# A change to a kernel

A Trainium2 kernel in raw Bass. Each change is traced through the code before it is run; then its result is given, and at the end why.

## The inputs

From the reference program:

~~~python
D_MODEL = 1024
BATCH = 1
SEQ = 256
DEPTH = 2
N_MIXERS = 3
N_HEADS = 8
HEAD_DIM = D_MODEL // N_HEADS
ROT_DIM = HEAD_DIM // 4
ROPE_THETA = 500000.0
MOBA_BLOCK = 256
MOBA_TOPK = 3
Q_CHUNK = 16
POOL_WINDOWS = (2, 4, 8, 16)
N_POOL_GROUPS = len(POOL_WINDOWS)
POOL_GROUP_DIM = D_MODEL // N_POOL_GROUPS
CONV_WIDTH = 3
D_FF = 4 * D_MODEL
NORM_EPS = 1e-6
NEG_INF = -1e30
CHUNK = 64
N_A_LAYERS = DEPTH // 2
N_B_LAYERS = DEPTH - N_A_LAYERS
MLA_HEADS = 8
Q_LORA = 384
KV_LORA = 256
NOPE_DIM = 128
ROPE_DIM = 64
V_DIM = 128
ROPE_THETA_2 = 10000.0
Q_BLOCK = 128
B_HEADS = 16
B_HEAD_DIM = 64
LEFT_CHUNKS = 8
BAND = (LEFT_CHUNKS + 1) * CHUNK
MAX_REL = 256
REL_TABLE = MAX_REL + CHUNK
D_FF_2 = -(-8 * D_MODEL // (3 * 256)) * 256
EPS = 1e-6
_drawn_inputs = setup_inputs
def setup_inputs(seed=0):
    out = dict(first_inputs(seed))
    for name, value in second_inputs(seed + 1).items():
        if name != "x":
            out[name + "_2"] = value
    return out
def setup_inputs(seed=0):
    import zlib
    import numpy as np
    out = dict(_drawn_inputs(seed))
    spreads = {}
    factors = {'norm_mix': 4.478, 'mla_g_q_2': 4.225, 'b_rel_table_2': 3.767}
    for name, (base, spread) in spreads.items():
        noise = np.random.default_rng([zlib.crc32(name.encode()), seed]).standard_normal(out[name].shape)
        drawn = base * np.exp(spread * noise) if base else spread * noise
        out[name] = __import__('jax').numpy.asarray(drawn.astype(out[name].dtype))
    for name, factor in factors.items():
        out[name] = (out[name] * factor).astype(out[name].dtype)
    return out
~~~

## The kernel

This version passes the check below. Parts that the changes do not touch are left out, as marked.

~~~python
from contextlib import ExitStack
import concourse.bass as bass
from concourse import mybir
F32 = mybir.dt.float32
F32R = mybir.dt.float32r
I32 = mybir.dt.int32
ALU = mybir.AluOpType
ACT = mybir.ActivationFunctionType
P = 128
T = 256
TT = T // P
D = 1024
# ... lines 13 to 15 left out
W = 2048
SLOTS = 4
HALF = 512
# ... lines 19 to 32 left out
C_IDENT = 0
# ... lines 34 to 42 left out
        first = len(CHUNKS)
# ... lines 44 to 46 left out
        first = len(CHUNKS)
# ... lines 48 to 54 left out
        first = len(CHUNKS)
# ... lines 56 to 83 left out
def place():
    ffn = {AT["ffn0"] + m for m in range(2, 3 * NF)} | {AT["ffn1"] + m for m in range(2, 3 * NF)}
    slot, prev, nth = [], [], []
    last = [-SLOTS + s for s in range(SLOTS)]
    count = [0] * SLOTS
# ... lines 89 to 96 left out
SLOT, PREV, NTH = place()
def due(cursor, w_o, h):
    return h >= 3 and PREV[cursor] < w_o + max(0, (h - 4) // 2)
ROWS = ["mix0", "mlp0", "mix1", "pool_scale", "mlp1", "final", "pre0", "lora", "post0", "fpre0",
        "fpost0", "kvsrc", "pre1", "post1", "fpre1", "fpost1"]
ROW = {name: i for i, name in enumerate(ROWS)}
ROW_SLOTS = 3
NORMS = ["mix0", "mlp0", "mix1", "mlp1", "final", "pre0", "lora", "post0", "fpre0", "fpost0",
         "kvsrc", "post1", "fpre1", "fpost1"]
NORM = {name: i for i, name in enumerate(NORMS)}
def two_blocks(nc, a, out):
    with ExitStack() as ctx:
        def sb(name, shape, dt=F32):
            return ctx.enter_context(nc.sbuf_tensor(name, shape, dt))
        def sem(name):
            return ctx.enter_context(nc.semaphore(name))
        raw = sb("raw", [P, SLOTS, W])
        whi = sb("whi", [P, SLOTS, W], F32R)
        wlo = sb("wlo", [P, SLOTS, W], F32R)
        x = sb("x", [P, TT, D])
        xs = sb("xs", [P, TT, D])
        junk = sb("junk", [P, D])
        act_hi = sb("act_hi", [P, KT, T], F32R)
        act_lo = sb("act_lo", [P, KT, T], F32R)
        rows = sb("rows", [P, ROW_SLOTS, D])
# ... lines 122 to 137 left out
        scale_row = sb("scale_row", [P, T])
# ... lines 139 to 154 left out
        V = xs
        V2 = arena[:, 2048:4096].rearrange("p (t n) -> p t n", t=TT)
        ident = const[:, C_IDENT:C_IDENT + P]
# ... lines 158 to 160 left out
        ps = ctx.enter_context(nc.psum_tensor("ps", [P, 8 * HALF], F32))
        def bank(b, lo=0, hi=HALF):
            return ps[:, b * HALF + lo:b * HALF + hi]
        w_loaded = [sem(f"w_loaded{s}") for s in range(SLOTS)]
        hi_ready = sem("hi_ready")
        lo_ready = sem("lo_ready")
        w_used = sem("w_used")
        row_loaded = [sem(f"row_loaded{s}") for s in range(ROW_SLOTS)]
        first_row_loaded = sem("first_row_loaded")
        first_half_loaded = sem("first_half_loaded")
        first_half_hi = sem("first_half_hi")
# ... lines 172 to 177 stand in the diff
        bias_loaded = [sem(f"bias_loaded{s}") for s in range(8)]
        bias_free = sem("bias_free")
        bias_edge = sem("bias_edge")
        bias_ready = sem("bias_ready")
        out_stored = sem("out_stored")
        chain = sem("chain")
        angle_ready = sem("angle_ready")
        trig_ready = sem("trig_ready")
        x_ready = sem("x_ready")
# ... lines 187 to 189 left out
        xs_ready = sem("xs_ready")
# ... lines 191 to 244 left out
        XR = {"mix0": 0, "mlp0": 1, "mix1": 2, "mlp1": 3, "final": 4, "pre0": 5, "fpre0": 6,
              "kvsrc": 7, "pre1": 7, "fpre1": 8}
        TURN = {"mix0": 0, "mlp0": 1, "mlp1": 2, "pre0": 3, "lora": 4, "fpre0": 5, "kvsrc": 6,
                "pre1": 7, "fpre1": 8}
        XSR = {"mix0": 0, "mlp0": 1, "mix1": 2, "mlp1": 3, "pre0": 4, "lora": 5, "fpre0": 6,
               "kvsrc": 7, "pre1": 8, "fpre1": 9}
        ACTN = {"mix0": 0, "mlp0": 1, "mix1": 2, "mlp1": 3, "pre0": 4, "lora": 5, "fpre0": 6,
                "kvsrc": 7, "pre1": 8, "fpre1": 9}
        ACC = {"wo": 0, "mlp0": 1, "mlp1": 2, "mwo": 3, "ffn0": 4, "bwo": 5, "ffn1": 6}
# ... lines 254 to 260 stand in the diff
            h, t = (p % 2, p // 2) if name in BY_TILES else (p // 2, p % 2)
            return h, t, slice(h * HALF, (h + 1) * HALF)
        def act_quarter(acts, name, p):
            h, t, _ = quarter(name, p)
            return acts[:, 4 * h:4 * h + 4, t * P:(t + 1) * P]
        def by_token(ap):
            return ap.rearrange("p (f t) -> p f t", t=T)
        scales_2 = scale_row[:, :].unsqueeze(1).broadcast_to([P, 2, T])
        def lora_acc(t, lo, hi):
            at = (2 * t + 1) * HALF - 352
# ... lines 271 to 275 left out
        w_qkv = a["attn_w_qkv"][0].rearrange("(h k p) (n f) -> h n p k f", h=2, p=P, f=HALF)
# ... lines 277 to 283 left out
        def source(kind, i):
            if kind == "qkv":
                return w_qkv[i % 2, QKV_ORDER[i // 2]]
            if kind == "wo":
                return two_rows(a["attn_w_o"][0])[i]
            if kind == "pool":
                return a["pool_w"][0].rearrange("g (k p) f -> p (g k) f", p=P)
            if kind == "wa":
                return two_rows(a["mla_w_a_2"][0])[i]
            if kind == "uqr":
                return a["mla_w_uq_2"][0].rearrange("(k p) (h d) -> p k h d", p=P, d=192)[:, :, :, 128:192]
            if kind == "uq":
                return a["mla_w_uq_2"][0].rearrange("(k p) (h d) -> p k h d", p=P, d=192)[:, :, 4 * i:4 * i + 4, 0:128]
            if kind == "ukv":
                return a["mla_w_ukv_2"][0].rearrange("(k p) (n f) -> n p k f", p=P, f=1024)[i]
            if kind == "mwo":
                return two_rows(a["mla_w_o_2"][0])[i]
            if kind == "kvk":
                return a["w_kv_shared_2"].rearrange("(k p) (n f) -> n p k f", p=P, f=FC)[i]
            if kind == "kvv":
                return a["w_kv_shared_2"].rearrange("(h k p) (n f) -> h n p k f", h=2, p=P, f=HALF)[i % 2, 2 + i // 2]
            if kind == "bq":
                return a["b_w_q_2"][0].rearrange("(k p) (n f) -> n p k f", p=P, f=FC)[i]
            if kind == "bwo":
                return two_rows(a["b_w_o_2"][0])[i]
            return {"up": w_up1, "down": w_down1, "gate2": w_gate2, "up2": w_up2,
                    "down2": w_down2}[kind][i[0], i[1]]
        row_source = {
            "mix0": a["norm_mix"][0:1, :], "mlp0": a["norm_mlp"][0:1, :], "mix1": a["norm_mix"][1:2, :],
# ... lines 313 to 315 left out
            "fpre0": a["ffn_pre_g_2"][0:1, :], "fpost0": a["ffn_post_g_2"][0:1, :],
            "kvsrc": a["kv_src_g_2"].rearrange("(a n) -> a n", a=1),
            "pre1": a["attn_pre_g_2"][1:2, :], "post1": a["attn_post_g_2"][1:2, :],
            "fpre1": a["ffn_pre_g_2"][1:2, :], "fpost1": a["ffn_post_g_2"][1:2, :],
# ... lines 320 to 322 left out
        for r, name in enumerate(ROWS):
            seen[r % ROW_SLOTS] += 0 if name == "mix0" else 32 if name == "lora" else 16
            ROW_LANDED[name] = seen[r % ROW_SLOTS]
        def row(name, lo=0, hi=D):
            return rows[:, ROW[name] % ROW_SLOTS, lo:hi]
        def wait_row(eng, name):
            if name == "mix0":
                eng.wait_ge(first_row_loaded, 16)
# ... lines 331 to 333 left out
        def _(sp):
            def load(c, s, src, width, freed):
                if freed is not None:
                    sp.wait_ge(lo_ready, freed)
                sp.dma_start(raw[:, s, 0:width].rearrange("p (k f) -> p k f", f=src.shape[-1]), src)\
                  .then_inc(w_loaded[s], 16)
            def load_one(c):
                kind, i, width = CHUNKS[c]
                if kind in ("uq", "uqr"):
                    s, n = SLOT[c], QL // P
                    sp.wait_ge(lo_ready, PREV[c] + 1)
                    src = source(kind, i)
                    dst = raw[:, s, 0:width].rearrange("p (k h d) -> p k h d", k=n, d=src.shape[-1])
                    for k in range(n):
                        sp.dma_start(dst[:, k], src[:, k]).then_inc(w_loaded[s], 16)
# ... lines 349 to 360 stand in the diff
                    sp.dma_start(const[:, C_CAUSAL:NCONST], a["const"][:, C_CAUSAL:NCONST])\
                      .then_inc(masks_loaded, 16)
            for layer in range(2):
                n0 = AT[f"mlp{layer}"]
                for m in range(3):
                    load_one(n0 + m)
                with sp.Fori(0, (NM - 2) // 2) as i:
                    for j in range(4):
                        c = n0 + 3 + j
                        src = w_up1[layer, i * 2 + 2 + j // 2] if j % 2 == 0 else w_down1[layer, i * 2 + 1 + j // 2]
                        sp.wait_ge(lo_ready, i * 4 + (c - 3))
                        sp.dma_start(raw[:, SLOT[c], :].rearrange("p (k f) -> p k f", f=src.shape[-1]), src)\
                          .then_inc(w_loaded[SLOT[c]], 16)
                load_one(n0 + 31)
                if layer == 0:
                    load_one(AT["pool"])
            for c in range(AT["wa"], AT["ffn0"]):
                load_one(c)
            for layer in range(2):
                n0 = AT[f"ffn{layer}"]
                for m in range(4):
                    load_one(n0 + m)
                with sp.Fori(1, NF - 1) as i:
                    for j, src in enumerate((w_down2[layer, i - 1], w_gate2[layer, i + 1], w_up2[layer, i + 1])):
                        c = n0 + 4 + j
                        sp.wait_ge(lo_ready, i * 3 + (c - 3 + 1 - 3))
                        sp.dma_start(raw[:, SLOT[c], :].rearrange("p (k f) -> p k f", f=src.shape[-1]), src)\
                          .then_inc(w_loaded[SLOT[c]], 16)
                load_one(n0 + 31)
                load_one(n0 + 32)
                if layer == 0:
                    for c in range(AT["kvk"], AT["ffn1"]):
                        load_one(c)
            for t in range(TT):
                for h in range(2):
                    sp.wait_ge(x_ready, 4 * 9 + 2 * t + h + 1)
                    cols = slice(h * HALF, (h + 1) * HALF)
                    sp.dma_start(out[0, t * P:(t + 1) * P, cols], x[:, t, cols]).then_inc(out_stored, 16)
            sp.wait_ge(out_stored, 16 * 2 * TT)
# ... lines 400 to 405 left out
        BOTH = "both token tiles"
# ... lines 407 to 417 left out
        def _(pool):
            def load_row(name):
# ... lines 420 to 423 left out
                if name == "lora":
                    pool.dma_start(rows[:, s, 0:QL], a["mla_g_q_2"][0:1, :].partition_broadcast(P)
                                 .rearrange("q a n -> q (a n)")).then_inc(row_loaded[s], 16)
                    pool.dma_start(rows[:, s, QL:QL + KVL], a["mla_g_kv_2"][0:1, :].partition_broadcast(P)
                                 .rearrange("q a n -> q (a n)")).then_inc(row_loaded[s], 16)
                else:
                    pool.dma_start(rows[:, s, :], row_source[name].partition_broadcast(P)
# ... lines 431 to 444 left out
            pool.wait_ge(hi_ready, 2)
# ... lines 446 to 460 left out
        def post_stats(act, sum_squares, root, name, done, acc):
# ... lines 462 to 464 left out
            act.wait_ge(w_used, done)
            sum_squares(name, 1, ps[:, D:2 * D], D)
            root(name, 1)
        def copy_heads(act, i):
            n = QKV_ORDER[i]
            dst = qT if n < 2 else kT
            for b in range(2):
                act.wait_ge(heads_turned, 2 * i + b + 1)
                h = 4 * (n % 2) + 2 * b
                nc.scalar.activation(dst[:, h:h + 2, :].rearrange("p h t -> p (h t)"),
                                     bank(4 + 2 * (i % 2) + b), ACT.Copy).then_inc(heads_copied, 1)
# ... lines 476 to 480 left out
        def _(act):
            cursor = [0]
# ... lines 483 to 487 left out
            def hi_part(s, width, loaded, freed):
                act.wait_ge(w_loaded[s], loaded)
                if freed is not None:
                    act.wait_ge(w_used, freed)
                nc.scalar.activation(whi[:, s, 0:width], raw[:, s, 0:width], ACT.Copy).then_inc(hi_ready, 1)
# ... lines 493 to 496 left out
            def hi_half():
                q = cursor[0]
                s, n = SLOT[q], half_done[0]
                if n == 0:
                    act.wait_ge(w_loaded[s], 16 * NTH[q])
# ... lines 502 to 504 left out
                if n:
                    ins.then_inc(hi_ready, 1)
# ... lines 507 to 517 left out
            def root(name, t, width=1):
                count = 2 if t is BOTH else 1
                act.wait_ge(var_ready, 2 * NORM[name] + (2 if t is BOTH else t + 1))
                nc.scalar.activation(norm_stat(name, t, 2, 0, width), norm_stat(name, t, 1, 0, width),
                                     ACT.Sqrt).then_inc(root_ready, count)
            def stats(name):
                for t in range(TT):
                    act.wait_ge(x_ready, x_done(name, t))
# ... lines 526 to 529 left out
            def copy_turned(name, parts=range(4)):
                for p in parts:
                    act.wait_ge(turned, 4 * TURN[name] + p + 1)
                    nc.scalar.activation(act_quarter(act_hi, name, p), bank(4 + p).rearrange("p (k t) -> p k t", t=P),
                                         ACT.Copy).then_inc(act_hi_ready, 1)
# ... lines 535 to 548 left out
            def copy_out(at, k):
                act.wait_ge(at.mixed, k + 1)
                nc.scalar.activation(act_hi[:, k, :], bank(7, 0, T), ACT.Copy).then_inc(at.o_hi, 1)
            def attention(at, w_o, fill):
                for h in range(at.heads + 3):
# ... lines 554 to 564 left out
                    if due(cursor[0], w_o, h):
# ... lines 566 to 576 left out
            def mlp_layer(f, layer):
# ... lines 578 to 583 left out
                def tail(i, first, last=False):
# ... lines 585 to 587 left out
                    nc.scalar.activation((last_hhi if last else hhi)[:, :, :].rearrange("p k t -> p (k t)"), hf, ACT.Copy)\
# ... lines 589 to 592 left out
                extra = cursor[0] - (n0 + 3)
                with act.Fori(0, (NM - 2) // 2) as n:
                    for u in range(2):
                        i = n * 2 + 1 + u
                        head(i, False)
                        for m in (3 + 2 * u + extra, 4 + 2 * u + extra):
                            c = n0 + m
                            hi_part(SLOT[c], W, n * 16 + 16 * NTH[c], n * 4 + (c - 3))
                        tail(i, False)
                cursor[0] = n0 + 31 + extra
                assert cursor[0] == n0 + 32
# ... lines 604 to 606 left out
            def ffn_layer(f):
# ... lines 608 to 613 left out
                def tail(i, first, last=False):
# ... lines 615 to 617 left out
                    nc.scalar.activation((last_hhi if last else hhi)[:, :, :].rearrange("p k t -> p (k t)"), hf, ACT.Copy)\
                        .then_inc(f.hi_done, 1)
                def part(c, n):
                    hi_part(SLOT[c], W, n * 16 + 16 * (NTH[c] - 1), n * 3 + (c - 2 - 3))
                hi_before(n0 + 1)
                assert cursor[0] == n0 + 4, (cursor[0], n0)
# ... lines 624 to 626 left out
                    part(n0 + 4, i)
                    head(i, False)
                    part(n0 + 5, i)
                    part(n0 + 6, i)
                    tail(i, False)
                cursor[0] = n0 + 31
                hi_next()
                hi_next()
                head(NF - 1, False)
# ... lines 636 to 650 stand in the diff
            nc.scalar.activation(sin[:, :, :], red[:, :, :], ACT.Sin).then_inc(trig_ready, 1)
            act.wait_ge(angle_ready, 2)
            nc.scalar.activation(cos[:, :, :], red2[:, :, :], ACT.Sin).then_inc(trig_ready, 1)
            act.wait_ge(scale_ready, 2)
            def copy_qkv(i):
                n = QKV_ORDER[i]
                hi_before(2 * i + 1)
                act.wait_ge(w_used, 2 * i + 2)
                dst = qk_tok[:, 0, n * HALF:(n + 1) * HALF] if n < 4 else V[:, 0, (n - 4) * HALF:(n - 3) * HALF]
                nc.scalar.activation(dst, bank(2 * (i % 2)), ACT.Copy, scale=norm_stat("mix0", 0, 6))\
# ... lines 661 to 673 left out
            copy_turned("mlp0")
# ... lines 675 to 678 left out
            for b in range(4):
                act.wait_ge(pooled, b + 1)
                nc.scalar.activation(act_hi[:, 2 * b:2 * b + 2, :].rearrange("p k t -> p (k t)"), bank(4 + b),
                                     ACT.Copy).then_inc(act_hi_ready, 1)
            hi_before(AT["pool"])
            copy_turned("mlp1")
# ... lines 685 to 687 left out
            copy_turned("pre0", (0, 1))
            hi_before(AT["wa"])
            stats("final")
            copy_turned("pre0", (2,))
            for t in range(TT):
                act.wait_ge(x_ready, x_done("pre0", t))
                act.wait_ge(squares, squares_after("pre0", t) - 1)
                sum_squares("pre0", t, x[:, t, :], D)
                if t == 0:
                    copy_turned("pre0", (3,))
# ... lines 698 to 703 left out
            def copy_lora(p):
# ... lines 705 to 708 left out
                nc.scalar.activation(act_hi[:, k0:k0 + n, t * P:(t + 1) * P],
                                     bank(b, 0, n * P).rearrange("p (k t) -> p k t", t=P), ACT.Copy)\
                    .then_inc(act_hi_ready, 1)
                if k1 == 6:
                    nc.scalar.activation(krT[:, t * P:(t + 1) * P], bank(b, n * P, (n + 1) * P), ACT.Copy)\
                        .then_inc(kr_copied, 1)
            def copy_q(j):
                act.wait_ge(w_used, AT["uq"] + j + 1)
                for b in range(2):
                    h = 4 * j + 2 * b
                    nc.scalar.activation(qT[:, h:h + 2, :].rearrange("p h t -> p (h t)"), bank((2, 4)[j] + b),
                                         ACT.Copy).then_inc(qn_copied, 1)
            def copy_keys(j):
                act.wait_ge(k_done, j + 1)
                for b in range(2):
                    nc.scalar.activation(kT[:, 4 * j + 2 * b:4 * j + 2 * b + 2, :].rearrange("p h t -> p (h t)"),
                                         bank((2, 0)[j] + b), ACT.Copy).then_inc(kn_copied, 1)
# ... lines 726 to 768 left out
            act.wait_ge(diagonal_ready, 2 * SPREAD["kvsrc"] + 2)
            for n in range(2):
# ... lines 771 to 773 left out
                nc.scalar.activation(V2[:, 0, n * HALF:(n + 1) * HALF], bank(2 * n), ACT.Copy,
                                     scale=norm_stat("kvsrc", 0, 6)).then_inc(vs_copied, 1)
# ... lines 776 to 791 left out
        def _(dve):
            cursor = [0]
# ... lines 794 to 798 left out
            def lo_part(s, width, value):
                dve.wait_ge(hi_ready, value)
                nc.vector.tensor_tensor(wlo[:, s, 0:width], raw[:, s, 0:width], whi[:, s, 0:width].bitcast(F32),
                                        ALU.subtract).then_inc(lo_ready, 1)
# ... lines 803 to 806 left out
            def lo_half():
                q = cursor[0]
                s, n = SLOT[q], half_done[0]
                dve.wait_ge(hi_ready, q + 1)
                cols = slice(n * D, (n + 1) * D)
# ... lines 812 to 814 left out
                if n:
                    ins.then_inc(lo_ready, 1)
# ... lines 817 to 855 left out
            def norm(name):
                inverse_root(name, BOTH)
                wait_row(dve, name)
                for p in range(4):
                    h, t, cols = quarter(name, p)
                    scaled(xs[:, t, cols], x[:, t, cols], name, t, row(name)[:, cols]).then_inc(xs_ready, 1)
                dve.wait_ge(xs_ready, 4 * XSR[name] + 4)
# ... lines 863 to 874 left out
            def late_roots(name, square=False):
# ... lines 876 to 879 left out
                else:
                    dve.sem_inc(scale_ready, 2)
            def gained(name, p):
                h, t, cols = quarter(name, p)
                if p == 0:
                    wait_row(dve, name)
                level = TAKEN_AT.get(name, name)
                dve.wait_ge(x_ready, 4 * XR[level] + p + 1 if name in BY_QUARTERS + BY_TILES else x_done(name, t))
                nc.vector.tensor_tensor(xs[:, t, cols], x[:, t, cols], row(name)[:, cols], ALU.mult)\
                    .then_inc(xs_ready, 1)
                if p == 3:
                    dve.wait_ge(xs_ready, 4 * XSR[name] + 4)
                    if name not in TAKEN_AT:
                        release_row()
            def release_row():
                dve.sem_inc(row_used, 1)
            def split_turned(name, parts=range(4)):
                for p in parts:
                    dve.wait_ge(act_hi_ready, 4 * ACTN[name] + p + 1)
                    nc.vector.tensor_tensor(act_quarter(act_lo, name, p), bank(4 + p).rearrange("p (k t) -> p k t", t=P),
                                            act_quarter(act_hi, name, p).bitcast(F32), ALU.subtract)\
                        .then_inc(act_lo_ready, 1)
            def residual(done, acc, scales=None, then=None):
                for p in range(4):
                    h, t, cols = quarter(then, p)
                    dve.wait_ge(*((acc_part, 3 * acc + p + 1) if p < 3 else (w_used, done)))
# ... lines 906 to 912 left out
                    ins.then_inc(x_ready, 1)
                    if then:
                        gained(then, p)
            def post(name, before=None, then=None):
                wait_row(dve, name)
                for t in range(TT):
# ... lines 919 to 921 left out
                    for h in range(2):
                        cols = slice(h * HALF, (h + 1) * HALF)
                        nc.vector.scalar_tensor_tensor(out=x[:, t, cols], in0=xs[:, t, cols],
                                                       scalar=norm_stat(name, t, 6), in1=x[:, t, cols],
                                                       op0=ALU.mult, op1=ALU.add).then_inc(x_ready, 1)
# ... lines 927 to 961 left out
            def split_out(at, k):
                dve.wait_ge(at.o_hi, k + 1)
                nc.vector.tensor_tensor(act_lo[:, k, :], bank(7, 0, T), act_hi[:, k, :].bitcast(F32),
                                        ALU.subtract).then_inc(at.o_lo, 1)
            def attention(at, masks, w_o, fill):
                for h in range(at.heads + 4):
# ... lines 968 to 978 left out
                    if h and due(cursor[0], w_o, h - 1):
# ... lines 980 to 988 left out
            def hidden_lo(f, i, last=False):
                hi, lo = (last_hhi, last_hlo) if last else (hhi, hlo)
                dve.wait_ge(f.hi_done, i + 1)
                nc.vector.tensor_tensor(lo[:, :, :].rearrange("p k t -> p (k t)"), hf,
                                        hi[:, :, :].rearrange("p k t -> p (k t)").bitcast(F32),
                                        ALU.subtract).then_inc(f.lo_done, 1)
            def mlp_layer(f, between=None):
# ... lines 996 to 1002 left out
                extra = cursor[0] - (n0 + 3)
                square(0, True)
                hidden_lo(f, 0)
                with dve.Fori(0, (NM - 2) // 2) as n:
                    for u in range(2):
                        i = n * 2 + 1 + u
                        square(i)
                        for m in (3 + 2 * u + extra, 4 + 2 * u + extra):
                            lo_part(SLOT[n0 + m], W, n * 4 + (n0 + m + 1))
                        hidden_lo(f, i)
                cursor[0] = n0 + 31 + extra
# ... lines 1014 to 1018 left out
            def ffn_layer(f, name):
# ... lines 1020 to 1038 left out
                with dve.Fori(1, NF - 1) as i:
                    lo_part(SLOT[n0 + 4], W, i * 3 + (n0 + 2))
                    scale_gate(i, i * 3 + n0)
                    lo_part(SLOT[n0 + 5], W, i * 3 + (n0 + 3))
                    gated(i, i * 3 + (n0 + 1))
                    lo_part(SLOT[n0 + 6], W, i * 3 + (n0 + 4))
                    hidden_lo(f, i)
                cursor[0] = n0 + 31
                lo_next()
                lo_next()
                scale_gate(NF - 1, n0 + 3 * (NF - 1))
# ... lines 1050 to 1067 stand in the diff
            link(nc.vector.tensor_copy(pos_f[:, :, :], pos_i[:, :, :]))
            dve.wait_ge(const_loaded, 16)
            for t in range(TT):
                nc.vector.tensor_scalar(ang[:, t, 0:ROT1], inv[:, 0:ROT1], pos_f[:, 0, t:t + 1], None, ALU.mult)
                ins = nc.vector.tensor_scalar(ang[:, t, ROT1:NA], inv[:, ROT1:NA], pos_f[:, 1, t:t + 1], None,
                                              ALU.mult)
            link(ins)
            link(nc.vector.tensor_scalar(turns[:, :, :], ang[:, :, :], INV_2PI, MAGIC, ALU.mult, ALU.add))
            link(nc.vector.tensor_scalar(turns[:, :, :], turns[:, :, :], -MAGIC, None, ALU.add))
            src = ang
            for n, part in enumerate((PI_A, PI_B, PI_C)):
# ... lines 1079 to 1083 left out
            dve.sem_inc(angle_ready, 1)
# ... lines 1085 to 1091 left out
            def copy_qkv(i):
# ... lines 1093 to 1095 left out
                dst = qk_tok[:, 1, n * HALF:(n + 1) * HALF] if n < 4 else V[:, 1, (n - 4) * HALF:(n - 3) * HALF]
                nc.vector.tensor_scalar(dst, bank(2 * (i % 2) + 1), norm_stat("mix0", 1, 6), None, ALU.mult)\
                    .then_inc(qkv_v, 1)
                if n < 4:
                    dve.wait_ge(qkv_v, i + 1)
                    dve.wait_ge(qkv_a, i + 1)
                    v4 = qk_tok[:, :, n * HALF:(n + 1) * HALF].rearrange("p t (h d) -> p t h d", d=HD1)
# ... lines 1103 to 1117 left out
            split_turned("mlp0")
# ... lines 1119 to 1123 left out
            for b in range(4):
                dve.wait_ge(act_hi_ready, 4 * ACTN["mix1"] + b + 1)
                nc.vector.tensor_tensor(act_lo[:, 2 * b:2 * b + 2, :].rearrange("p k t -> p (k t)"), bank(4 + b),
                                        act_hi[:, 2 * b:2 * b + 2, :].rearrange("p k t -> p (k t)").bitcast(F32),
                                        ALU.subtract).then_inc(act_lo_ready, 1)
            lo_before(AT["pool"])
            wait_row(dve, "pool_scale")
            for p in range(4):
                h, t, cols = quarter("mlp1", p)
                dve.wait_ge(*((pool_part, p + 1) if p < 3 else (w_used, AT["pool"] + 1)))
                link(nc.vector.tensor_tensor(xs[:, t, cols], bank(2 * t + h), row("pool_scale")[:, cols], ALU.mult))
                nc.vector.tensor_tensor(x[:, t, cols], x[:, t, cols], xs[:, t, cols], ALU.add).then_inc(x_ready, 1)
                gained("mlp1", p)
            release_row()
            split_turned("mlp1")
# ... lines 1139 to 1149 left out
            for p in range(4):
                h, t, cols = quarter("pre0", p)
                nc.vector.tensor_tensor(x[:, t, cols], x[:, t, cols], row("final")[:, cols], ALU.mult)\
                    .then_inc(x_ready, 1)
# ... lines 1154 to 1160 left out
            dve.wait_ge(x_ready, 4 * XR["pre0"] + 4)
            dve.sem_inc(row_used, 2)
            lo_before(AT["wa"] + 2)
            def lora_gained(t):
                nc.vector.tensor_tensor(xs[:, t, 0:QL + KVL], lora_acc(t, 0, QL + KVL), row("lora", 0, QL + KVL),
                                        ALU.mult).then_inc(xs_ready, 1)
# ... lines 1167 to 1190 left out
            dve.wait_ge(xs_ready, 4 * XSR["lora"] + 2)
# ... lines 1192 to 1222 left out
            for t in range(TT):
# ... lines 1224 to 1229 left out
                dve.sem_inc(xs_ready, 1)
# ... lines 1231 to 1246 left out
            dve.sem_inc(qr_roped, 1)
            def copy_values(j):
                dve.wait_ge(w_used, AT["ukv"] + j + 1)
                nc.vector.tensor_copy(V[:, 1, j * HALF:(j + 1) * HALF], bank((1, 3)[j])).then_inc(v_copied, 1)
# ... lines 1251 to 1264 left out
            split_turned("fpre0")
            diagonals("fpre0")
            ffn_layer(ffn[0], "fpre0")
            lo_before(ffn[0].first + 32)
            post("fpost0", "fpre0", "kvsrc")
            split_turned("kvsrc")
            diagonals("kvsrc")
            dve.wait_ge(turned, 4 * TURN["kvsrc"] + 4)
            for p in range(4):
                gained("pre1", p)
            copy_scales("kvsrc")
# ... lines 1276 to 1280 left out
            for n in range(2):
# ... lines 1282 to 1284 left out
                nc.vector.tensor_scalar(V2[:, 1, n * HALF:(n + 1) * HALF], bank(2 * n + 1),
                                        norm_stat("kvsrc", 1, 6), None, ALU.mult).then_inc(v_copied, 1)
            split_turned("pre1")
# ... lines 1288 to 1310 left out
            post("post1", None, "fpre1")
            split_turned("fpre1")
            diagonals("fpre1")
            ffn_layer(ffn[1], "fpre1")
            post("fpost1", "fpre1")
        @block.tensor
        def _(pe):
            def wait_chunk(value):
                pe.wait_ge(lo_ready, value)
            def product(dst, left, right, start, stop, **kw):
                nc.tensor.matmul(dst, lhsT=left[0], rhs=right[0], start=start, stop=False, **kw)
                nc.tensor.matmul(dst, lhsT=left[0], rhs=right[1], start=False, stop=False, **kw)
                return nc.tensor.matmul(dst, lhsT=left[1], rhs=right[0], start=False, stop=stop, **kw)
            def slot(c):
                s = SLOT[c]
                return (whi[:, s, :], wlo[:, s, :])
            def cols(w, lo, hi):
                return (w[0][:, lo:hi], w[1][:, lo:hi])
            def acts(k, lo=0, hi=T):
                return (act_hi[:, k, lo:hi], act_lo[:, k, lo:hi])
            BUSY = {"mlp1": (2, 3, 3, 2, 1), "pre0": (4, 1, 0, 0, 0), "mlp0": (0, 1, 1, 0, 1),
                    "fpre0": (4, 1, 6, 1, 2), "kvsrc": (8, 1, 6, 1, 2),
                    "fpre1": (4, 1, 6, 1, 2),
                    moba: (0, 0, 0, 0), mla: (0, 0, 0, 0)}
            def keep_busy(n, b):
                for _ in range(n):
                    nc.tensor.matmul(bank(b, 0, T), lhsT=ident, rhs=const[:, C_BAND:C_BAND + T],
# ... lines 1338 to 1348 stand in the diff
                    k0, k1 = blocks[h]
                    for k in range(k0, k1):
                        ins = nc.tensor.transpose(bank(4 + p, (k - k0) * P, (k - k0 + 1) * P),
                                                  xs[:, t, k * P:(k + 1) * P], ident)
                    ins.then_inc(turned, 1)
                if name in BUSY and 3 in parts:
                    keep_busy(BUSY[name][4], 0)
            def turn_lora(p):
                t, k0, k1 = LORA_PARTS[p]
                pe.wait_ge(xs_ready, 4 * XSR["lora"] + p + 1)
                for k in range(k0, k1):
                    ins = nc.tensor.transpose(bank(LORA_BANKS[p], (k - k0) * P, (k - k0 + 1) * P),
                                              xs[:, t, k * P:(k + 1) * P], ident)
                ins.then_inc(turned, 1)
            def wait_acts(name, count=4):
                pe.wait_ge(act_lo_ready, 4 * ACTN[name] + count)
            QUARTERS = [(h, t) for h in range(2) for t in range(TT)]
            TILES = [(h, t) for t in range(TT) for h in range(2)]
            def rows_out(w, k0, left, first, last, final=None, rows_of=(0, 1)):
                for n, (half, t) in enumerate(final or TILES):
                    for k in rows_of:
                        ins = product(bank(2 * t + half), left(k0 + k, t),
                                      cols(w, k * D + half * HALF, k * D + (half + 1) * HALF),
# ... lines 1372 to 1376 left out
            def tiles_out(w, b, enter=None, columns=(0, 1)):
                for f in columns:
                    for k in range(KT):
                        if enter and f == 0 and k % 4 == 0:
                            wait_acts(enter, 3 + k // 4 if enter in BY_TILES else 2 + 2 * (k // 4))
                        ins = product(bank(b, f * T, (f + 1) * T),
                                      cols(w, k * FC + f * P, k * FC + (f + 1) * P), acts(k),
# ... lines 1384 to 1392 left out
            def head_out(first, k, final, tiles=range(TT)):
# ... lines 1394 to 1396 left out
                if k == KT - 1:
                    rows_out(slot(c), k - 1, lambda k, t: acts(k, t * P, (t + 1) * P), False, True, final, (1,))\
                        .then_inc(w_used, 1)
                else:
                    at = (k % 2) * D
                    for t in tiles:
                        for half in range(2):
                            ins = product(bank(2 * t + half), acts(k, t * P, (t + 1) * P),
                                          cols(slot(c), at + half * HALF, at + (half + 1) * HALF),
# ... lines 1406 to 1408 left out
            def turn_probs(at, g, buffer):
# ... lines 1410 to 1412 left out
                for b in range(3):
                    ins = nc.tensor.transpose(bank(6, b * P, (b + 1) * P),
                                              probs[:, buffer, b * P:(b + 1) * P], ident)
# ... lines 1416 to 1456 left out
            def pair_values(at, value, j):
# ... lines 1458 to 1460 left out
                for b in range(2):
                    for e in range(2):
                        o = ps[64 * e:64 * (e + 1), 7 * HALF + b * P:7 * HALF + T]
# ... lines 1464 to 1480 left out
            def mlp_layer(f, norm):
                n0 = f.first
                def up(c, i, value, first=False, second=False):
# ... lines 1484 to 1486 left out
                    tiles_out(slot(c), 5 if first else 4, norm if first else None).then_inc(w_used, 1)
                def down(c, i, value, first=False, last=False):
# ... lines 1489 to 1491 left out
                    rows_out(slot(c), 0, lambda k, t: (hi[:, k, t * P:(t + 1) * P], lo[:, k, t * P:(t + 1) * P]),
# ... lines 1493 to 1502 left out
            def ffn_layer(f, norm):
                n0 = f.first
                def gate_up(c, i, value, first=False):
# ... lines 1506 to 1508 left out
                    tiles_out(slot(c), 4, norm if first else None).then_inc(w_used, 1)
# ... lines 1510 to 1514 left out
                    tiles_out(slot(c + 1), 5).then_inc(w_used, 1)
                def down(c, i, value, first=False, last=False):
                    wait_chunk(value)
                    pe.wait_ge(f.lo_done, i + 1)
                    hi, lo = (last_hhi, last_hlo) if last else (hhi, hlo)
                    rows_out(slot(c), 0, lambda k, t: (hi[:, k, t * P:(t + 1) * P], lo[:, k, t * P:(t + 1) * P]),
                             first, last, TILES if last else None).then_inc(w_used, 1)
                gate_up(n0, 0, n0 + 1, True)
                gate_up(n0 + 2, 1, n0 + 3)
                down(n0 + 4, 0, n0 + 5, first=True)
                with pe.Fori(2, NF) as i:
# ... lines 1526 to 1550 stand in the diff
                                      cols(slot(c), k * HALF, (k + 1) * HALF),
                                      start=kh == 0 and k == 0, stop=kh == 1 and k == 3)
                ins.then_inc(w_used, 1)
            def turn_heads(i):
                n = QKV_ORDER[i]
                pe.wait_ge(roped, i + 1)
                if i == 0:
                    wait_acts("mix0")
                if i >= 2:
                    pe.wait_ge(heads_copied, 2 * (i - 1))
                for b in range(2):
                    for h in range(2):
                        for t in range(TT):
                            col = n * HALF + (2 * b + h) * HD1
                            ins = nc.tensor.transpose(
                                bank(4 + 2 * (i % 2) + b, h * T + t * P, h * T + (t + 1) * P),
                                qk_tok[:, t, col:col + HD1], ident)
# ... lines 1568 to 1583 left out
            def keys(t):
                return slice(0, (t + 1) * P)
# ... lines 1586 to 1589 left out
            turn("mlp0")
# ... lines 1591 to 1593 left out
            for kk in range(KT):
                if kk % 4 == 0:
                    pe.wait_ge(xs_ready, 4 * XSR["mix1"] + 2 + 2 * (kk // 4))
# ... lines 1597 to 1599 left out
                nc.tensor.matmul(o, lhsT=xs[:, 0, kk * P:(kk + 1) * P], rhs=const[:, band:band + T],
                                 start=True, stop=False)
                ins = nc.tensor.matmul(o[:, P:T], lhsT=xs[:, 1, kk * P:(kk + 1) * P],
# ... lines 1603 to 1607 left out
            for n, (h, t) in enumerate(QUARTERS):
                wait_acts("mix1", 2 * h + 2)
                for g in (2 * h, 2 * h + 1):
                    for k in range(2):
                        ins = product(bank(2 * t + h, (g % 2) * FC, (g % 2 + 1) * FC),
                                      acts(2 * g + k, t * P, (t + 1) * P),
                                      cols(slot(c), (2 * g + k) * FC, (2 * g + k + 1) * FC),
                                      start=k == 0, stop=k == 1)
                ins.then_inc(pool_part if n < 3 else w_used, 1)
            turn("mlp1")
            mlp_layer(mlp[1], "mlp1")
            turn("pre0", parts=(0, 1))
# ... lines 1620 to 1718 left out
            for j in range(4):
# ... lines 1720 to 1723 left out
                tiles_out(slot(c), 4 + j % 2, "kvsrc" if j == 0 else None).then_inc(w_used, 1)
# ... lines 1725 to 1746 left out
            for j in range(4):
                c = AT["bq"] + j
                wait_chunk(c + 1)
                if j < 2:
                    tiles_out(slot(c), 4 + j, "pre1" if j == 0 else None).then_inc(w_used, 1)
# ... lines 1752 to 1758 left out
                tiles_out(slot(c), 3 - j, columns=(1,)).then_inc(w_used, 1)
# ... lines 1760 to 1807 left out
~~~

## The check

Each version is built for the chip and then run in the instruction-level simulator with its race detector on. The run must end, and the outputs must be finite and agree with the reference within bounds. A version can fail by a data race, a semaphore race, a deadlock, NaN or inf, wrong values, a read of memory that it has not written, or a refusal by the build. The simulator fills memory that was never written with NaN and refuses most reads of bytes that still belong to an earlier tile.

## Change 1, to the kernel above

~~~diff
--- before.py
+++ after.py
@@ -172,6 +172,12 @@
         first_half_lo = sem("first_half_lo")
         row_used = sem("row_used")
         x_loaded = sem("x_loaded")
+        x_rest_loaded = sem("x_rest_loaded")
+        second_half_loaded = sem("second_half_loaded")
+        second_half_hi = sem("second_half_hi")
+        second_half_lo = sem("second_half_lo")
+        ones_made = sem("ones_made")
+        first_row_spread = sem("first_row_spread")
         const_loaded = sem("const_loaded")
         masks_loaded = sem("masks_loaded")
         pos_loaded = sem("pos_loaded")
@@ -254,7 +260,7 @@
         BY_QUARTERS = ("mlp0", "mix1", "mlp1", "final", "pre0")
         def x_done(name, t):
             return 4 * XR[name] + (3 + t if name in BY_QUARTERS else 2 * (t + 1))
-        BY_TILES = ("fpre0", "kvsrc", "pre1", "fpre1")
+        BY_TILES = ("mix0", "fpre0", "kvsrc", "pre1", "fpre1")
         TAKEN_AT = {"pre0": "final"}
         SPREAD = {"fpre0": 0, "kvsrc": 1, "fpre1": 2}
         def quarter(name, p):
@@ -349,12 +355,16 @@
                     return
                 load(c, SLOT[c], source(kind, i), width, PREV[c] + 1 if PREV[c] >= 0 else None)
             sp.dma_start(const[:, 0:C_CAUSAL], a["const"][:, 0:C_CAUSAL]).then_inc(const_loaded, 16)
-            sp.dma_start(x[:, :, :], a["x"][0].rearrange("(t p) n -> p t n", p=P)).then_inc(x_loaded, 16)
-            first = source("qkv", 0)
-            for h, landed in enumerate((first_half_loaded, w_loaded[SLOT[0]])):
-                sp.dma_start(raw[:, SLOT[0], h * D:(h + 1) * D].rearrange("p (k f) -> p k f", f=HALF),
-                             first[:, 2 * h:2 * h + 2]).then_inc(landed, 16)
-            load_one(1)
+            x_rows = a["x"][0].rearrange("(t p) n -> p t n", p=P)
+            def load_half(c, h, landed):
+                sp.dma_start(raw[:, SLOT[c], h * D:(h + 1) * D].rearrange("p (k f) -> p k f", f=HALF),
+                             source("qkv", c)[:, 2 * h:2 * h + 2]).then_inc(landed, 16)
+            sp.dma_start(x[:, 0, :], x_rows[:, 0, :]).then_inc(x_loaded, 16)
+            load_half(0, 0, first_half_loaded)
+            sp.dma_start(x[:, 1, :], x_rows[:, 1, :]).then_inc(x_rest_loaded, 16)
+            load_half(0, 1, w_loaded[SLOT[0]])
+            load_half(1, 0, second_half_loaded)
+            load_half(1, 1, w_loaded[SLOT[1]])
             for c in range(2, AT["mlp0"]):
                 load_one(c)
                 if c == 5:
@@ -636,15 +646,19 @@
                 tail(NF - 1, False, True)
                 preload(ACT.Sqrt)
                 hi_before(n0 + 3 * (NF - 1) + 1)
-            act.dma_start(rows[:, 0, :], row_source["mix0"].partition_broadcast(P)
-                          .rearrange("q a n -> q (a n)")).then_inc(first_row_loaded, 16)
-            copy_turned("mix0", (0, 1))
-            for h, landed in enumerate((first_half_loaded, w_loaded[SLOT[0]])):
+            act.dma_start(rows[0:1, 0, :], row_source["mix0"].rearrange("a n -> a n")).then_inc(first_row_loaded, 16)
+            def hi_part_of(c, h, landed, done):
                 act.wait_ge(landed, 16)
-                nc.scalar.activation(whi[:, SLOT[0], h * D:(h + 1) * D], raw[:, SLOT[0], h * D:(h + 1) * D],
-                                     ACT.Copy).then_inc(hi_ready if h else first_half_hi, 1)
-            cursor[0] = 1
-            copy_turned("mix0", (2, 3))
+                nc.scalar.activation(whi[:, SLOT[c], h * D:(h + 1) * D], raw[:, SLOT[c], h * D:(h + 1) * D],
+                                     ACT.Copy).then_inc(done, 1)
+            copy_turned("mix0", (0,))
+            hi_part_of(0, 0, first_half_loaded, first_half_hi)
+            copy_turned("mix0", (1, 2))
+            hi_part_of(0, 1, w_loaded[SLOT[0]], hi_ready)
+            copy_turned("mix0", (3,))
+            hi_part_of(1, 0, second_half_loaded, second_half_hi)
+            hi_part_of(1, 1, w_loaded[SLOT[1]], hi_ready)
+            cursor[0] = 2
             hi_before(0)
             stats("mix0")
             act.wait_ge(angle_ready, 1)
@@ -1050,18 +1064,34 @@
                 gated(NF - 1, n0 + 3 * (NF - 1) + 1)
                 hidden_lo(f, NF - 1, True)
                 lo_before(n0 + 3 * (NF - 1) + 1)
+            nc.vector.memset(scale_row[0:1, 0:P], 1.0).then_inc(ones_made, 1)
+            def first_gained(p):
+                h, t, cols = quarter("mix0", p)
+                nc.vector.tensor_tensor(xs[:, t, cols], x[:, t, cols], bank(2 + h), ALU.mult).then_inc(xs_ready, 1)
+            def lo_part_of(c, h, made, count, done):
+                cols = slice(h * D, (h + 1) * D)
+                dve.wait_ge(made, count)
+                nc.vector.tensor_tensor(wlo[:, SLOT[c], cols], raw[:, SLOT[c], cols],
+                                        whi[:, SLOT[c], cols].bitcast(F32), ALU.subtract).then_inc(done, 1)
+            dve.wait_ge(first_row_spread, 1)
             dve.wait_ge(x_loaded, 16)
-            dve.sem_inc(x_ready, 4)
-            for p in range(4):
-                gained("mix0", p)
-            split_turned("mix0", (0, 1))
-            for h, done in enumerate((first_half_lo, lo_ready)):
-                dve.wait_ge(hi_ready if h else first_half_hi, 1)
-                cols = slice(h * D, (h + 1) * D)
-                nc.vector.tensor_tensor(wlo[:, SLOT[0], cols], raw[:, SLOT[0], cols],
-                                        whi[:, SLOT[0], cols].bitcast(F32), ALU.subtract).then_inc(done, 1)
-            cursor[0] = 1
-            split_turned("mix0", (2, 3))
+            dve.sem_inc(x_ready, 2)
+            first_gained(0)
+            first_gained(1)
+            split_turned("mix0", (0,))
+            dve.wait_ge(x_rest_loaded, 16)
+            dve.sem_inc(x_ready, 2)
+            first_gained(2)
+            lo_part_of(0, 0, first_half_hi, 1, first_half_lo)
+            split_turned("mix0", (1, 2))
+            lo_part_of(0, 1, hi_ready, 1, lo_ready)
+            first_gained(3)
+            dve.wait_ge(xs_ready, 4 * XSR["mix0"] + 4)
+            release_row()
+            lo_part_of(1, 0, second_half_hi, 1, second_half_lo)
+            split_turned("mix0", (3,))
+            lo_part_of(1, 1, hi_ready, 2, lo_ready)
+            cursor[0] = 2
             lo_before(0)
             late_roots("mix0")
             dve.wait_ge(pos_loaded, 32)
@@ -1338,11 +1368,18 @@
                                      start=True, stop=True)
             def turn(name, blocks=((0, 4), (4, 8)), parts=range(4)):
                 if name == "mix0":
+                    pe.wait_ge(ones_made, 1)
+                    pe.wait_ge(first_row_loaded, 16)
+                    for h in range(2):
+                        ins = nc.tensor.matmul(bank(2 + h), lhsT=scale_row[0:1, 0:P],
+                                               rhs=rows[0:1, 0, h * HALF:(h + 1) * HALF], start=True, stop=True)
+                    ins.then_inc(first_row_spread, 1)
                     pe.wait_ge(const_loaded, 16)
-                    for _ in range(8):
-                        nc.tensor.matmul(bank(7, 0, P), lhsT=ident, rhs=ident, start=True, stop=True)
                 for p in parts:
                     h, t, _ = quarter(name, p)
+                    if name == "mix0":
+                        for _ in range((3, 0, 3, 0)[p]):
+                            nc.tensor.matmul(bank(7, 0, P), lhsT=ident, rhs=ident, start=True, stop=True)
                     if name in BUSY:
                         keep_busy(BUSY[name][p], 7)
                     pe.wait_ge(xs_ready, 4 * XSR[name] + p + 1)
@@ -1526,25 +1563,28 @@
                     gate_up(n0 + 5, i, i * 3 + (n0 + 6 - 6))
                     down(n0 + 7, i - 1, i * 3 + (n0 + 8 - 6))
                 down(n0 + 32, NF - 1, n0 + 33, last=True)
-            turn("mix0")
+            turn("mix0", parts=(0, 1, 2))
             def qkv_products(i, kh):
                 c = 2 * i + kh
-                if c == 0:
-                    wait_acts("mix0", 2)
+                if c < 2:
+                    half_lo = (first_half_lo, second_half_lo)[c]
                     for h in range(2):
-                        pe.wait_ge(*((lo_ready, 1) if h else (first_half_lo, 1)))
+                        pe.wait_ge(*((lo_ready, c + 1) if h else (half_lo, 1)))
                         for t in range(TT):
+                            if h == 0:
+                                wait_acts("mix0", c + 1 + 2 * t)
                             for k in range(2 * h, 2 * h + 2):
-                                ins = product(bank(t), acts(k, t * P, (t + 1) * P),
-                                              cols(slot(c), k * HALF, (k + 1) * HALF), start=k == 0, stop=False)
+                                ins = product(bank(t), acts(4 * c + k, t * P, (t + 1) * P),
+                                              cols(slot(c), k * HALF, (k + 1) * HALF),
+                                              start=c == 0 and k == 0, stop=c == 1 and k == 3)
+                        if c == 0 and h == 0:
+                            turn("mix0", parts=(3,))
                     ins.then_inc(w_used, 1)
                     return
                 wait_chunk(c + 1)
                 if i >= 2 and kh == 0:
                     pe.wait_ge(qkv_a, i - 1)
                     pe.wait_ge(qkv_v, i - 1)
-                if i == 0:
-                    wait_acts("mix0", 2 * kh + 2)
                 for t in range(TT):
                     for k in range(4):
                         ins = product(bank(2 * (i % 2) + t), acts(4 * kh + k, t * P, (t + 1) * P),
~~~

### Trace

1. The hunks in order, without judgement.
   - Semaphores: six new names, among them `ones_made`, `first_row_spread`, `x_rest_loaded` and the `second_half_*` trio.
   - Order: "mix0" joins `BY_TILES`, so `quarter("mix0", p)` gives (h,t) = (0,0), (1,0), (0,1), (1,1) for p = 0..3.
   - SP: x is loaded in two tiles and chunks 0 and 1 in halves, on separate semaphores.
   - ACT: the mix0 row goes only to `rows[0:1, 0, :]`. The copies of quarters interleave with four half splits, and `cursor[0] = 2`.
   - DVE: a memset of `scale_row[0:1, 0:P]`, four `first_gained` reading `bank(2 + h)`, four `lo_part_of`, and an explicit `release_row()`.
   - PE, `turn`: for "mix0", two matmuls from `scale_row` and `rows` into banks 2 and 3, an increment of `first_row_spread`, and warm-up matmuls into bank 7.
   - PE, products: `turn("mix0", parts=(0, 1, 2))` first, then `turn("mix0", parts=(3,))` inside `qkv_products(0, 0)`. The branch `c < 2` covers both first chunks.

2. Loads and counts. Chunk 0: `first_half_loaded` reaches 16 by half 0 and `w_loaded[SLOT[0]]` reaches 16 by half 1. Chunk 1 is the same with `second_half_loaded` and `w_loaded[SLOT[1]]`. Each wait of 16 has one DMA behind it, so DMAs in flight never mix on a semaphore. `hi_ready` is 1 after `hi_part_of(0, 1,...)` and 2 after `hi_part_of(1, 1,...)`; `lo_ready` likewise. These match the DVE waits `hi_ready, 1` and `hi_ready, 2` and the PE wait `lo_ready, c + 1`.

3. x tiles. `x_done("mix0", t)` is 2(t+1), that is 2 and 4. DVE waits `x_loaded` and adds 2, then waits `x_rest_loaded` and adds 2. `stats` therefore reads each tile after it has landed. `first_gained(2)` is the first read of `x[:, 1]`, and it follows `dve.wait_ge(x_rest_loaded, 16)`.

4. The first row spread. Are the operands written and legal? `scale_row[0:1, 0:P]` is set to 1.0, and `ones_made` is attached to that memset. `rows[0:1, 0, :]` is covered by `first_row_loaded` at 16. Both are fp32 in SBUF with one contraction partition; the output is 128 partitions by 512 fp32, one bank each. The second matmul carries the `first_row_spread` increment, and the Trainium skill's TensorE page says matmuls complete in program order, so value 1 covers banks 2 and 3. DVE waits for it before `first_gained(0)`. `first_gained` has one PSUM input, which VectorE may read.

5. Values. The spread gives 1.0 times the gain on all partitions, and quarter p multiplies columns h by `bank(2 + h)`. Columns 0 to 511 go with bank 2 and 512 to 1023 with bank 3, as intended.

6. Activation counts in the products. For c=0 the waits are `wait_acts("mix0", 1)` and `(…, 3)`: quarter 0 is (0,0) and quarter 2 is (0,1), the k 0..3 blocks of both tiles. For c=1 they are 2 and 4: quarters 1 and 3, k 4..7. `acts(4 * c + k)` agrees. `start` is true for c=0, k=0 and `stop` for c=1, k=3, in banks 0 and 1 separately; the group stays open across the chunks without another start in those banks.

7. Can the engines block one another? PE does quarters 0 and 1 at `xs_ready` 1 and 2. ACT copies quarter 0, and DVE splits it, then makes `first_gained(2)`. PE turns quarter 2. ACT does half 0 of chunk 0, copies 1 and 2, then half 1. DVE does `lo_part_of(0, 0)`, splits 1 and 2, does `lo_part_of(0, 1)`, then `first_gained(3)`. PE enters `qkv_products(0, 0)`, gets `first_half_lo`, `act_lo_ready` 1 and 3, and then reaches part 3, which needs `xs_ready` 4 from `first_gained(3)`. ACT copies 3 and makes the chunk 1 halves; DVE follows. No cycle appears.

8. What does the second call of `turn` do besides part 3? The block under `if name == "mix0":` has no test of `parts`. So `turn("mix0", parts=(3,))` again runs `wait_ge(ones_made, 1)` and `wait_ge(first_row_loaded, 16)`, both already met, and again issues
   `nc.tensor.matmul(bank(2 + h), lhsT=scale_row[0:1, 0:P], rhs=rows[0:1, 0, ...], start=True, stop=True)`
   for h = 0 and 1. `first_row_spread` goes to 2. The wait for 1 stays unambiguous, since the first increment precedes the second on PE, but the banks are now rewritten.

9. Who reads bank 3 near that time? `first_gained(3)` has h=1, t=1 and reads `bank(3)` on DVE. The DVE order is `split_turned("mix0", (1, 2))`, `lo_part_of(0, 1, hi_ready, 1, lo_ready)`, `first_gained(3)`. The strongest facts PE holds before the repeated matmuls are `first_half_lo` at 1 and `act_lo_ready` at 3. Both come from DVE instructions issued before `first_gained(3)`. PE's `lo_ready, 1` wait is in the h=1 trip, after the turn, and would not cover the read anyway. The wait that would, `xs_ready` at 4, stands in the parts loop, after the matmuls. In the other direction, DVE waits among others for `first_row_spread` at 1 and `hi_ready` at 1; none of its waits before `first_gained(3)` implies the second pair has ended. The TensorE write of bank 3 and the VectorE read of bank 3 are unordered both ways.

10. Does it matter that the values are the same? Not for a race. The PSUM page of the Trainium skill says a TensorE write and a VectorE read on one bank and quadrant at once raise `PSUM_COLLISION`, and colliding reads return wrong data. Bank 2 is safer: its last first-stage reader, `first_gained(2)`, precedes the third `act_lo_ready` increment.

11. The repeated matmuls also read `rows[0:1, 0, :]`. DVE calls `release_row()` after `xs_ready` 4, and `pool_scale`, index 3, uses slot 3 % 3 = 0. Nothing in DVE's path to that release waits for PE's second read. The waits in `load_row` are among the lines left out, so this second hazard is only likely.

12. Later reuse of banks 2 and 3: `qkv_products(1, 0)` follows on PE and waits for `lo_ready` 3, behind `first_gained(3)` on DVE. The first-stage reads are therefore over by then. That place closes.

13. Weighing. Loads, counts, quarter order and progress all close. The repeated preamble in the second `turn("mix0", ...)` leaves PE's write of bank 3 unordered with `first_gained(3)` on every schedule, as a relation between instructions. It comes earlier than the possible conflict on row slot 0. The forecast is a data race on PSUM bank 3.

Verdict before the run: it fails with a data race (chance of passing: 4 in 100).

### Result

The version failed with a data race.

~~~text
PsumBankConflict: PSUM bank conflict (core 0): PE WRITE(ps) and the earlier DVE READ(ps) both use PSUM bank 3, partitions 0-31, and nothing orders them: the earlier instruction is DVE instruction #10 and engine PE is only synchronized with DVE instructions through #8.
Prior Instruction I-1426 : DVE TensorTensor out=[dt.float32@xs_set+1536:[[2048, 128], [1, 512]]] in=[dt.float32@x_set+1536:[[2048, 128], [1, 512]], dt.float32@ps_set+1536:[[4096, 128], [1, 512]]] op=AluOpType.mult  update:S[xs_ready]++1
Current Instruction I-2884 :  PE Matmult out=[dt.float32@ps_set+1536:[[4096, 128], [1, 512]]] in=[dt.float32@rows_set+512:[[3072, 1], [1, 512]], dt.float32@scale_row_set:[[256, 1], [1, 128]]] start_tensor_calc=True stop_tensor_calc=True tile_size=(32, 128) tile_position=(0, 0)  update:S[first_row_spread]++1
~~~

## Trying a fix

Steps 8 and 9 found this: PE I-2884, the repeated spread matmul from `turn("mix0", parts=(3,))`, writes bank 3, while DVE #10, I-1426, is `first_gained(3)`. PE is synchronized only through #8. The spread must be issued once, with part 0.

~~~diff
--- before.py
+++ after.py
@@ -1368,5 +1368,5 @@
                                      start=True, stop=True)
             def turn(name, blocks=((0, 4), (4, 8)), parts=range(4)):
-                if name == "mix0":
+                if name == "mix0" and 0 in parts:
                     pe.wait_ge(ones_made, 1)
                     pe.wait_ge(first_row_loaded, 16)
~~~

Only the first call now enters the preamble, so banks 2 and 3 are written before `first_row_spread` reaches 1 and not again until chunk 2, behind `xs_ready` 4. The second read of row slot 0 goes as well. `const_loaded` was already awaited on PE, and no wait needs `first_row_spread` at 2. The remaining risk is a fault hidden by the early stop, perhaps in left-out lines; the counts and the engine order close on the printed ones. Chance of passing: 88 in 100.

The patched version passed the check.

The run confirms that the spread and its waits are needed only once; the patched version was not run on a chip. The patch cures the fault: the second pair of matmuls is gone, and no wait was added. It gives up no part of the change and no intended overlap. The preamble could also stand outside `turn`, before `turn("mix0", parts=(0, 1, 2))`.

## Why change 1 failed

The deciding rule, that different engines are kept apart per PSUM bank and quadrant, is in the message and in the Trainium skill's PSUM page. Before the change `turn("mix0")` was one call, its preamble wrote only bank 7, and the gain row came by DMA, so `gained` read no PSUM. On a chip the fault would do harm whenever the write and the read overlap, although the rewritten values are identical.

The trace in hindsight. Steps 8 and 9 decided it, and both hold. Step 10's reason for bank 2 holds too: `first_gained(2)` is #5. Step 11 rested on the left-out waits of `load_row` and was marked likely; the result does not settle it. The patched version lacks that second read of `rows[0:1, 0, :]`, and its remaining read precedes `first_row_spread` at 1. Its pass also supports the closures of steps 2, 3, 6 and 7 in the simulator.

To carry over. When a helper with a one-time preamble is split into several calls by `parts`, check whether the preamble runs on each call. Drop each repeated PSUM write that is not needed, and order the others against every access by another engine to the same bank and quadrant.
